# A change to a kernel

A Trainium2 kernel in raw Bass. Each change is traced through the code before it is run; then its result is given, and at the end why.

## The inputs

From the reference program:

~~~python
D_MODEL = 1024
BATCH = 1
SEQ = 256
DEPTH = 2
CTX_LEN = 256
GRID_W = 64
N_MIXERS = 2
N_HEADS = 16
N_KV_HEADS = 4
HEAD_DIM = D_MODEL // N_HEADS
KV_GROUP = N_HEADS // N_KV_HEADS
ROPE_PAIRS_PER_AXIS = HEAD_DIM // 4
ROPE_THETA = 10000.0
Q_BLOCK = 128
CONV_WIDTH = 31
CONV_PAD = CONV_WIDTH // 2
D_FF = (((8 * D_MODEL + 2) // 3 + 255) // 256) * 256
N_CONV_LAYERS = (DEPTH + N_MIXERS - 1) // N_MIXERS
N_ATTN_LAYERS = DEPTH // N_MIXERS
N_MOD = 6
EPS = 1e-6
HEAD_DIM_2 = 64
ROPE_DIMS = HEAD_DIM_2 // 4
ROPE_THETA_2 = 500000.0
CONV_W = 3
CONV_WIDTH_2 = 512
DIFF_HEADS = 4
DIFF_V_DIM = 2 * HEAD_DIM_2
NSA_HEADS = 8
NSA_GROUPS = 2
NSA_HPG = NSA_HEADS // NSA_GROUPS
CMP_BLOCK = 32
CMP_STRIDE = 16
SEL_BLOCK = 64
SEL_TOPK = 16
N_LOCAL_SEL = 2
WINDOW = 512
PHI_HIDDEN = 128
BRANCH_WIDTH = 512
N_BRANCHES = 3
D_FF_2 = 2816
ALPHA = (2 * DEPTH) ** 0.25
BETA = (8 * DEPTH) ** -0.25
LN_EPS = 1e-5
NEG = -1e30
BIG = 1e30
D_IN = sum(COL_SIZES)
def setup_inputs(seed=0):
    out = dict(first_inputs(seed))
    for name, value in second_inputs(seed + 1).items():
        if name != "x":
            out[name + "_2"] = value
    return out
def setup_inputs(seed=0):
    import zlib
    import numpy as np
    out = dict(_drawn_inputs(seed))
    spreads = {}
    factors = {'conv_b_pw1': 8.0,
     'conv_b_dw': 7.356,
     'conv_ln_b': 8.0,
     'conv_b_pw2': 6.771,
     'attn_q_g': 8.0,
     'attn_k_g': 8.0,
     'diff_subln_2': 8.0,
     'nsa_cmp_pos_2': 7.119,
     'ffn_conv_b_2': 6.073}
    for name, (base, spread) in spreads.items():
        noise = np.random.default_rng([zlib.crc32(name.encode()), seed]).standard_normal(out[name].shape)
        drawn = base * np.exp(spread * noise) if base else spread * noise
        out[name] = __import__('jax').numpy.asarray(drawn.astype(out[name].dtype))
    for name, factor in factors.items():
        out[name] = (out[name] * factor).astype(out[name].dtype)
    return out
~~~

## The kernel

This version passes the check below. Parts that the changes do not touch are left out, as marked.

~~~python
import numpy as np
from contextlib import ExitStack
import concourse.bass as bass
from concourse import mybir
F32 = mybir.dt.float32
F32R = mybir.dt.float32r
ACT = mybir.ActivationFunctionType
ALU = mybir.AluOpType
AX = mybir.AxisListType.X
D = 1024
T = 256
FT = 22
PIECE = 1024
# ... lines 14 to 16 left out
AHEAD = NPIECE - 1
NEXT = NPIECE
ALPHA = 4 ** 0.25
HD = 64
SC = HD ** -0.5
# ... lines 22 to 28 stand in the diff
FFN1 = [11, 11]
FIRST = 4
MODS = {"S0": (0, 2, 2), "S1": (1, 2, 2), "C": (4, 4, 1), "N": (8, 2, 1), "F": (10, 3, 1), "A": (13, 3, 1),
        "T0": (16, 4, 1), "T1": (20, 2, 1), "G": (22, 2, 1)}
MOST = 4
# ... lines 34 to 38 left out
def stream_blocks():
# ... lines 40 to 43 left out
    def run(tiles, first, k0=0, kt=8, then=()):
        group(tiles[:first], k0, kt)
        mod(*then)
        for t in tiles[first:]:
            group([t], k0, kt)
    def cols(name, idx, c0, n, width):
        b.extend(("w", name, idx, k * 128, c0, n, width) for k in range(8))
    def mod(*names):
        for name in names:
            for g in mod_groups(name):
                b.extend(("raw", "w_mod", (g // 12,), k * 128, g % 12 * 512, 512, 512) for k in range(8))
    def ffn(up, down, l, parts, then=()):
        j0 = 0
        for n in parts:
            run([(name, (l,), c0 + j * 128) for j in range(j0, j0 + n) for name, c0 in up], FIRST, then=() if j0 else then)
            run([(down, (l,), m * 128) for m in range(8)], FIRST, j0, n)
            j0 += n
    w13 = (("ffn_w1", 0), ("ffn_w3", 0))
    pw1 = [("conv_w_pw1", (0,), (o + j) * 128) for j in range(8) for o in (8, 0)]
    mod("S0")
    group(pw1[:FIRST], 0, 4)
    mod("S1")
# ... lines 66 to 73 stand in the diff
    mod("A")
    run([("attn_wq", (0,), m * 128) for m in range(8)], 1)
    mod("T0", "T1")
    run([("attn_wo", (0,), m * 128) for m in range(8)], FIRST)
    ffn(w13, "ffn_w2", 1, FFN1, ["G"])
    for l in range(2):
        def z(*tiles, first=1):
# ... lines 81 to 100 left out
    out, at = [], 0
# ... lines 102 to 109 left out
    off, at = {}, 0
# ... lines 111 to 125 left out
    off, at = {}, 0
# ... lines 127 to 136 left out
    def sig(self, name, *points):
        if name not in self.sems:
            self.sems[name] = self.make(name)
        self.value[name] = self.value.get(name, 0) + 1
        for p in points:
            assert not self.final or self.point[p] == (name, self.value[name]), p
            assert self.final or p not in self.point, p
            self.point[p] = (name, self.value[name])
        return self.sems[name]
    def on(self, *point):
        if not self.final:
            return None, 0
        name, v = self.point[point]
        return self.sems[name], v
# ... lines 151 to 154 left out
        self.e, self.got = e, {}
    def wait_ge(self, s, v):
        if s is not None and v > self.got.get(id(s), 0):
            self.e.wait_ge(s, v)
            self.got[id(s)] = v
# ... lines 160 to 165 left out
class Slots:
    def __init__(self, ev):
        self.ev, self.bufs, self.turn, self.held, self.until, self.before = ev, {}, {}, {}, {}, {}
    def place(self, stage, name, kind, ids, aps):
        self.bufs[stage, name] = (kind, ids, aps)
        self.turn[stage, name] = 0
# ... lines 172 to 188 left out
    def at(self, key):
        if key not in self.until:
            return next(iter(self.until.values()))[1]
        return self.until[key][1]
def build(nc, wstream, vecs_d, const_d, xin, out):
# ... lines 194 to 204 left out
    blocks = [(at // PIECE, at % PIECE, blk[6], at % PIECE + blk[6] == PIECE, blk[0]) for at, blk in plan]
    ctx = ExitStack()
    with ctx:
        def sb(name, shape, dt=F32):
            return ctx.enter_context(nc.sbuf_tensor(name, shape, dt))
# ... lines 210 to 215 left out
        Y = sb("Y", [128, 4096])
# ... lines 217 to 219 left out
        MA = sb("MA", [128, 2, 4, 2, 8])
# ... lines 221 to 223 left out
        tmpb = sb("tmpb", [128, NTMP, 512])
        rtb = sb("rtb", [128, 2, T])
        def overlay(*specs):
            held = [nc.sbuf_tensor(name, shape, dt) for name, shape, dt in specs]
            got = [h.__enter__() for h in held]
# ... lines 229 to 235 stand in the diff
                       (f"NQ{l}", [128, 4, T], F32), (f"KD{l}", [128, 2, 2, T], F32), (f"VD{l}", [128, 2, 2, 2, 64], F32),
                       (f"YCh{l}", [128, 4, T], F32R), (f"YCl{l}", [128, 4, T], F32R)) for l in range(2)]
        FH = [overlay((f"fh{l}", [128, 16, T], F32R), (f"fl{l}", [128, 16, T], F32R)) for l in range(2)]
        banks = [ctx.enter_context(nc.psum_tensor(f"pb{i}", [128, 512], F32)) for i in range(8)]
        ev = Events(lambda name: ctx.enter_context(nc.semaphore(name)))
        sig, on, now = ev.sig, ev.on, ev.now
# ... lines 242 to 247 left out
        slots = Slots(ev)
        slots.place(0, "pm", "bank", [2, 3, 4, 1, 0], [banks[i][:, :] for i in (2, 3, 4, 1, 0)])
        slots.place(0, "pt", "bank", range(5, 7), [b[:, :] for b in banks[5:7]])
        slots.place(0, "pst", "bank", [7], [banks[7][:, :]])
        slots.place(0, "root", "root", range(3), [SM[:, 218 + 8 * i:226 + 8 * i] for i in range(3)])
        slots.place(0, "small", "small", range(8), [SM[:, 16 + 12 * i:28 + 12 * i] for i in range(8)])
        slots.place(-2, "pm", "bank", range(0, 5), [b[:, :] for b in banks[0:5]])
        slots.place(-2, "pt", "bank", range(5, 7), [b[:, :] for b in banks[5:7]])
        slots.place(-2, "pst", "bank", [7], [banks[7][:, :]])
# ... lines 257 to 269 stand in the diff
        scratch(1.3, sq=[1, 2, 3, 0], accb=[5], accc=[6], xz=[7, 4], s=[8, 9, 10])
        scratch(1.4, row=[0], root=[8, 9], rt=[1, 2, 3, 10], mt=[4, 5, 6, 7])
        scratch(2, hr=[1, 2, 3, 4, 7, 8], hq=[9, 10], wide=[5, 6])
        scratch(3, row=[0], p=[5, 6, 7, 8, 9, 10])
        scratch(4, row=[0], sq=[1, 2, 3], acc=[4], t=[5, 6, 7], s=[8, 9, 10])
        for l in range(2):
            scratch(9 + 10 * l, r=[2, 3, 4, 5, 6, 7, 8, 9, 10])
# ... lines 277 to 284 left out
        def con(name, a=0, b=None, p0=0, p1=128):
            n = dict(CONSTS)[name]
            return CON[p0:p1, coff[name] + a:coff[name] + (n if b is None else b)]
        def vec(name, i=0, n=1):
            return VEC[:, voff[name] + i:voff[name] + i + n]
# ... lines 290 to 305 left out
        def two(ap):
            return ap.rearrange("p (s t) -> p s t", s=2)
# ... lines 308 to 327 left out
        tile_turn, turn_tag = {}, {}
# ... lines 329 to 333 left out
        def on_pool(s):
            tag = turn_tag.get(s, "")
            if s in [tile_turn[key] + 5 for key in (("wo2", 0, 7), ("wo2", 1, 7), ("down2", 0, 1, 7))]:
                return True
            if tag == "wo" and s <= tile_turn["q", 7] + 5:
                return False
            if tag in ("wo", "wo2", "down2"):
                return True
            if tag == "pw1":
# ... lines 343 to 348 stand in the diff
                return s % 3 == 2
            return False
        def sync(e):
            w = Seen(e)
            def load(dst, src, s):
# ... lines 354 to 374 left out
        def tensor(e):
# ... lines 376 to 379 left out
            part = [-2]
            def block(kind):
                raw_ = kind == "raw"
                p, o, width, last, got = queue[raw_][at[raw_]]
# ... lines 384 to 386 left out
            def bank(ring, key, *until):
                for u in slots.take(part[0], ring, key, *until):
                    w.wait_ge(*u)
                return slots.at(key)
# ... lines 391 to 394 left out
            def lin_first(keys, kt, src, n, high, low, until=None, between=lambda k: None, idle=0):
                got = [bank("pm", ("lin",) + key, *(until(key) if until else [("ev",) + key])) for key in keys]
                warm(got[0], idle)
                for k in range(kt):
                    xh, xl = src(k)
# ... lines 400 to 415 left out
                    for ti, key in enumerate(keys):
                        p, last, hi = held[ti]
                        i = e.matmul(got[ti][:, 0:n], hi, xl, start=False, stop=k == kt - 1)
                        points = ([("wdone", p)] if last else []) + ([("lin",) + key] if k == kt - 1 else [])
# ... lines 420 to 422 left out
            def lin(keys, kt, src, n, xon, until=None, between=lambda k: None, idle=0):
                got = [bank("pm", ("lin",) + key, *(until(key) if until else [("ev",) + key])) for key in keys]
                warm(got[0], idle)
                for k in range(kt):
                    for ti, key in enumerate(keys):
# ... lines 428 to 432 left out
                        xh, xl = src(k)
# ... lines 434 to 440 left out
                        points = ([("wdone", p)] if last else []) + ([("lin",) + key] if k == kt - 1 else [])
# ... lines 442 to 448 left out
            def lin_tok(key, kind, n, tiles, src, xon, until):
                got = [bank("pm", ("lin", key, s), *until(s)) for s in range(tiles)]
                for k in range(8):
# ... lines 452 to 455 left out
                    xh, xl = src(k)
# ... lines 457 to 459 left out
                    for s in range(tiles):
# ... lines 461 to 464 left out
                        points = ([("wdone", p)] if last and s == tiles - 1 else []) + ([("lin", key, s)] if k == 7 else [])
                        if points:
                            i.then_inc(sig("pe_lin", *points), 1)
            def mod_half(name, m, half):
# ... lines 469 to 481 left out
                for c in range(4):
# ... lines 483 to 485 left out
                    if c % 2:
                        points = [("wdone", p)] + ([("modmm", name)] if last and c == 3 else [])
# ... lines 488 to 490 left out
            def feed(*names):
                pend.extend((name, m, half) for name in names for m in range(MODS[name][1]) for half in range(2))
            def bite(n):
                for name, m, half in pend[:n]:
                    mod_half(name, m, half)
                del pend[:n]
# ... lines 497 to 508 left out
            def sums(key, tile, b, n, start, stop, point, mat="mean", parts=1):
# ... lines 510 to 514 left out
            def quarters(S, tile, n, start, stop, point):
                b = slots.at(("stat", S))
                for c in range(4):
                    i = e.matmul(b[32 * c:32 * c + 32, 0:n // 4], con("mean", 0, 32), tile[:, c * n // 4:(c + 1) * n // 4],
                                 start=start, stop=stop)
                i.then_inc(sig("pe_stat", point), 1)
# ... lines 521 to 553 left out
            def acc_sums(S, n, until=None):
# ... lines 555 to 558 left out
                w.wait_ge(*on("sq", S, 7))
# ... lines 560 to 581 left out
            def x_sums(R, n, own=range(8)):
                bank("pst", ("stat", R), ("root", R))
                for k in range(8):
                    w.wait_ge(*on("sq", R, k))
# ... lines 586 to 601 left out
            def second(k):
                if k == 0:
                    bite(2)
                if k == 1:
                    bite(1)
                if k == 2:
                    mod_tr()
# ... lines 609 to 649 stand in the diff
                    bank("norm", ("stat", "cz"), ("rec", "cvm"))
# ... lines 651 to 668 stand in the diff
                lin([("pw2", m)], 8, H2, 512, hx("cn"))
            feed("F")
            sums3("y0", "r0", lambda: bite(1))
            widen("y0", 512, ("rdone", "r0", 7), idle=2)
            widen("r0", 512, ("mt", "n1", 7))
# ... lines 674 to 702 left out
            def head_sums(key, n):
                b = bank("pst", ("stat", key), ("root", key))
                w.wait_ge(*on("sq", key))
# ... lines 706 to 740 left out
            def a_scores(n0):
# ... lines 742 to 748 left out
                for t in range(3):
                    for n in (n0, n0 + 1):
                        rows = slice(64 * (n % 2), 64 * (n % 2) + 64)
# ... lines 752 to 802 left out
            for l in range(2):
# ... lines 804 to 814 left out
                def early(i):
# ... lines 816 to 819 left out
                    elif what[0] == "hidden":
                        b = bank("pst", ("hidrow", l), ("hidcopy", l))
                        for kv in range(2):
                            kb3 = slots.at(("kb", l, kv)).rearrange("p (l m) -> p l m", l=16)
                            w.wait_ge(*on("kbp", l, kv))
                            for half in range(2):
# ... lines 826 to 828 left out
                                for k in range(8):
                                    c = k % 4
                                    i_ = e.matmul(b[32 * c:32 * c + 32, 128 * kv:128 * kv + 128], kb3[:, half * 8 + k, :],
# ... lines 832 to 837 left out
                def hidden_sum():
# ... lines 839 to 841 left out
                    for kv in range(2):
                        i_ = e.matmul(b[:, 30 * kv:30 * kv + 30], t[:, 128 * kv:128 * kv + 128], con("blocks", 0, 30),
                                      start=True, stop=True)
                    i_.then_inc(sig("pe_cmp", ("hid", l)), 1)
                def hidden_w2():
# ... lines 847 to 850 left out
                    for g in range(2):
                        i_ = e.matmul(b[0:15, 64 + g * 64:128 + g * 64], gl[:, 30 + g * 15:45 + g * 15],
# ... lines 853 to 950 left out
                def n_values(hp):
# ... lines 952 to 959 left out
                    for br in range(2):
                        for h, y in halves:
                            e.matmul(y, VD[:, 0, br, h // 4, :], two(slots.at(("nT", l, h, br)))[:, 0, :], start=False, stop=False)
                        for h, y in halves:
                            i_ = e.matmul(y[:, 128:T], VD[:, 1, br, h // 4, :], two(slots.at(("nT", l, h, br)))[:, 1, 128:T],
# ... lines 965 to 996 left out
                def centered(F, keys, kt, src, xh, xo):
# ... lines 998 to 1003 left out
                    def token_sums(bk, o, t, start, stop, point):
                        for c in range(4):
                            i_ = e.matmul(bk[32 * c:32 * c + 32, o:o + T // 4], con("mean", 0, 32),
# ... lines 1007 to 1042 left out
        def scalar(e):
            w = Seen(e)
            nxt = [0]
            rows = []
            def hi_to(key, ahead=None):
                for s in range(nxt[0], reach(key, ahead) + 1):
                    p = split_of[s]
                    w.wait_ge(*landed(p))
                    if s >= NPIECE:
                        w.wait_ge(*on("wdone", split_of[s - NPIECE]))
                    e.activation(whi[:, s % NPIECE, :], raw[:, p % NRAW, :], ACT.Copy).then_inc(sig("act_hi", ("hi", p)), 1)
                    nxt[0] = s + 1
            def buf(stage, ring, key, *until):
                for u in slots.take(stage, ring, key, *until):
                    w.wait_ge(*u)
                return slots.at(key)
# ... lines 1059 to 1077 left out
            def acc_square(stage, S, k, src, shape=lambda t: t, last=7):
# ... lines 1079 to 1082 left out
                e.activation(shape(t), src, ACT.Square).then_inc(sig("act_sq", ("sq", S, k)), 1)
            def z_square(stage, S, k, slot):
# ... lines 1085 to 1090 left out
                for s in range(2):
                    i = e.activation(t[:, s * T:(s + 1) * T], Y[:, k * 512 + s * T:k * 512 + (s + 1) * T], ACT.Square,
                                     scale=MA[:, 0, slot, s, k:k + 1])
                i.then_inc(sig("act_sq", ("sq", key, k)), 1)
            def root_y(stage, S, R):
                t = buf(stage, "root", ("root", S), ("spread", S), ("root", R))
                w.wait_ge(*con_in)
                w.wait_ge(*on("sums", S + "c"))
                e.activation(t[:, 0:128], slots.at(("stat", S))[:, 0:128], ACT.Sqrt, bias=con("eps6")).then_inc(
                    sig("act_root", ("root", S)), 1)
            def root_x(stage, S, R):
                t = buf(stage, "root", ("root", R), ("spread", R))
                w.wait_ge(*on("mean2", R))
                e.activation(t[:, 0:128], slots.at(("root", S))[:, 128:256], ACT.Sqrt, bias=con("eps6")).then_inc(
                    sig("act_root", ("root", R)), 1)
            def x_square(R, k, n):
# ... lines 1107 to 1109 left out
                e.activation(two(t) if n == 512 else t[:, 0:T], src, ACT.Square).then_inc(sig("act_sq", ("sq", R, k)), 1)
            def modulated(S, l, shift, segs, k):
                t = slots.at(("mt", S, k))
                w.wait_ge(*on("mod", l, 2 * shift + k // 4))
                w.wait_ge(*on("mt", S, k))
                for s in range(segs):
                    i = e.activation(Hh[:, k * 512 + s * T:k * 512 + (s + 1) * T], t[:, s * T:(s + 1) * T], ACT.Identity,
                                     bias=mvec(l, shift, s, k))
# ... lines 1118 to 1120 left out
            e.activation(csz[:, :, 2 * MOST - 2:2 * MOST], vec("c", 0, 16).rearrange("p (s k) -> p k s", s=2), ACT.Silu).then_inc(
# ... lines 1122 to 1127 left out
            e.activation(XM[:, :], slots.at(("stat", "x0"))[:, 0:128], ACT.Copy).then_inc(sig("act_root", ("xm",)), 1)
# ... lines 1129 to 1131 left out
            for k in range(8):
                modulated("n0", 0, 0, 2, k)
                if k == 0:
                    hi_to(("pw1", 0), -2)
                if k == 3:
                    row(1, "S1")
                    hi_to(("pw1", 0), -1)
# ... lines 1139 to 1168 stand in the diff
            w.wait_ge(*on("sums", "cv"))
            e.activation(t[:, 256:384], slots.at(("stat", "cz"))[:, 0:128], ACT.Square).then_inc(sig("act_root", ("cm2",)), 1)
            w.wait_ge(*on("cvar"))
            e.activation(t[:, 0:128], t[:, 0:128], ACT.Sqrt, bias=con("eps6")).then_inc(sig("act_root", ("root", "cv")), 1)
            preload(ACT.Silu)
            for k in range(8):
                t = slots.at(("ct", k))
                w.wait_ge(*on("ct", k))
                e.activation(t, t, ACT.Silu, bias=vec("conv_ln_b", k), scale=vec("conv_ln_g", k)).then_inc(
                    sig("act_x", ("csl", k)), 1)
                w.wait_ge(*on("csl", k))
                e.activation(H2(k)[0], t, ACT.Copy).then_inc(sig("act_x", ("xh", "cn", k)), 1)
                if k == 1:
                    row(1, "N")
            for m in range(8):
# ... lines 1184 to 1190 left out
                e.activation(y, slots.at(("lin", "pw2", m)), ACT.Identity, bias=vec("conv_b_pw2", m)).then_inc(
# ... lines 1192 to 1209 left out
            def ffn(l, parts, n, Yk, stage):
                j0 = 0
                for pi, cnt in enumerate(parts):
                    def hidden(j):
# ... lines 1214 to 1216 left out
                        e.activation(hid(l, j - j0, n)[0], slots.at(("fs", l, j))[:, 0:n], ACT.Copy).then_inc(
# ... lines 1218 to 1635 left out
        def vector(e):
            w = Seen(e)
            nxt = [0]
            def lo_to(key, ahead=None):
                for s in range(nxt[0], reach(key, ahead) + 1):
                    nxt[0] = s + 1
                    if on_pool(s):
                        continue
                    p = split_of[s]
                    i = s % NPIECE
                    w.wait_ge(*on("hi", p))
                    e.tensor_tensor(wlo[:, i, :], raw[:, p % NRAW, :], f32(whi[:, i, :]), ALU.subtract).then_inc(
                        sig("dve_lo", ("lo", p)), 1)
            def buf(stage, ring, key, *until):
                for u in slots.take(stage, ring, key, *until):
                    w.wait_ge(*u)
                return slots.at(key)
# ... lines 1653 to 1662 left out
                e.tensor_tensor(acc, acc, slots.at(("sq", S, k))[:, 0:n], ALU.add).then_inc(sig("dve_acc", *points), 1)
# ... lines 1664 to 1770 left out
            def residual_norm(stage, R, S, l0, slot0, N, l1, slot1, shift, ready=None):
# ... lines 1772 to 1795 left out
                def mt(k):
# ... lines 1797 to 1804 left out
                    i.then_inc(sig("dve_x", ("mt", N, k)), 1)
                def low(k):
                    t = slots.at(("mt", N, k))
                    w.wait_ge(*on("xh", N, k))
# ... lines 1809 to 1812 left out
                    i.then_inc(sig("dve_x", ("xl", N, k)), 1)
                rt(0)
                w.wait_ge(*on("rt", R, 0))
                e.tensor_tensor(X[:, 0:2, 0, :], X[:, 0:2, 0, :], two(slots.at(("rt", R, 0))), ALU.add).then_inc(
# ... lines 1817 to 1842 left out
            def first_norm(k):
                if k == 1:
                    lo_to(("pw1", 0), -2)
                if k == 3:
                    mod_add("S1")
                    mod_scale(0, 0, 1, 0, 1.0, 4, 8)
                if k in (4, 6):
                    lo_to(("pw1", 0), k // 2 - 3)
# ... lines 1851 to 1857 stand in the diff
                    u = U[:, k, :, i:i + T]
                    wt = vec("conv_w_dw", i * 8 + k)
                    points = [("tap", k, i)] + ([("cv", k)] if i == CONVW - 1 else [])
                    if i == 0:
                        w.wait_ge(*on("u", k))
                        c = e.tensor_scalar(y, u, wt, vec("conv_b_dw", k), ALU.mult, ALU.add)
                    else:
                        w.wait_ge(*on("tap", k, i - 1))
                        c = e.scalar_tensor_tensor(out=y, in0=u, scalar=wt, in1=y, op0=ALU.mult, op1=ALU.add)
                    c.then_inc(sig("dve_conv", *points), 1)
                del taps[:n]
            for j in range(8):
# ... lines 1870 to 1873 left out
                w.wait_ge(*on("ev", "pw1", 2 * j))
                w.wait_ge(*on("lin", "pw1", 2 * j + 1))
                e.scalar_tensor_tensor(out=U[:, j, :, PAD:PAD + T], in0=two(slots.at(("lin", "pw1", 2 * j + 1))),
                                       scalar=vec("conv_b_pw1", j), in1=two(t), op0=ALU.add, op1=ALU.mult).then_inc(
# ... lines 1878 to 1881 left out
            def shift(k):
                y = Y[:, k * 512:(k + 1) * 512]
                w.wait_ge(*on("shift"))
                w.wait_ge(*on("cv", k))
                e.tensor_tensor(y, y, slots.at("shift"), ALU.subtract).then_inc(sig("dve_y", ("fin", k)), 1)
            tap(20)
# ... lines 1888 to 1903 stand in the diff
            e.tensor_tensor(t[:, 0:128], slots.at(("stat", "cv"))[:, 0:128], t[:, 256:384], ALU.subtract).then_inc(
                sig("dve_rec", ("cvar",)), 1)
            w.wait_ge(*on("root", "cv"))
            e.reciprocal(t[:, 0:128], t[:, 0:128]).then_inc(sig("dve_rec", ("rec", "cv")), 1)
            w.wait_ge(*on("rec", "cv"))
            e.tensor_tensor(t[:, 128:256], z, t[:, 0:128], ALU.mult).then_inc(sig("dve_rec", ("rec", "cvm")), 1)
            def conv_lo(k):
# ... lines 1911 to 1917 stand in the diff
                w.wait_ge(*on("spread", "cvm"))
                w.wait_ge(*on("ctm", k))
                e.tensor_tensor(t, t, slots.at(("spread", "cvm")), ALU.subtract).then_inc(sig("dve_x", ("ct", k)), 1)
            conv_scaled(0)
# ... lines 1922 to 1939 left out
            def ffn(l, parts, n, Yk):
                j0 = 0
                for pi, cnt in enumerate(parts):
                    def low(j):
                        hi, lo = hid(l, j - j0, n)
                        w.wait_ge(*on("hidh", l, j))
                        e.tensor_tensor(lo, slots.at(("fs", l, j))[:, 0:n], f32(hi), ALU.subtract).then_inc(
# ... lines 1947 to 2113 left out
            for l in range(2):
# ... lines 2115 to 2240 left out
                        e.tensor_tensor(s3[:, par:8:2, :], slots.at(("cs", l, qt, par))[:, 0:60].rearrange("p (h n) -> p h n", h=4),
                                        con("cmpadd", qt * 15, qt * 15 + 15).rearrange("p (o n) -> p o n", o=1).broadcast_to((128, 4, 15)),
                                        ALU.add).then_inc(sig("dve_cmp", ("cadd", l, qt, par)), 1)
# ... lines 2244 to 2351 left out
                            e.tensor_tensor(mg, mg, t2, ALU.add).then_inc(sig("dve_y", ("mgadd" if br == 1 else "mg", l, m)), 1)
# ... lines 2353 to 2356 left out
                def centered(F, keys, then):
# ... lines 2358 to 2360 left out
                    def less(m):
                        points = [("cent", l, F, m)] + ([("less4", l, F)] if m == 3 else [])
                        e.tensor_tensor(ysl(m), ysl(m), s, ALU.subtract).then_inc(sig("dve_y", *points), 1)
# ... lines 2364 to 2369 left out
                    part = slots.at(("mean4", l, F))[:, T:2 * T]
# ... lines 2371 to 2411 left out
                    e.tensor_tensor(ds, ds, ysl(7), ALU.add).then_inc(sig("dve_y", ("ldsum", l, F)), 1)
# ... lines 2413 to 2423 left out
                        e.tensor_tensor(ysl(k), ysl(k), db, ALU.subtract).then_inc(sig("dve_y", ("lessd", l, F, k)), 1)
# ... lines 2425 to 2453 left out
                for pi, cnt in enumerate(FFN1):
# ... lines 2455 to 2461 left out
                        e.tensor_tensor(FH[l][1][:, j - j0, :], slots.at(("cv", l, j))[:, T:2 * T], f32(FH[l][0][:, j - j0, :]),
                                        ALU.subtract).then_inc(sig("dve_hid", ("fl", l, j)), 1)
                    for j in range(j0, j0 + cnt):
                        t = slots.at(("cv", l, j))
                        for s in range(2):
                            key = ("up2", l, j, s)
                            bk = slots.at(("lin",) + key)
                            cv = t[:, s * T:(s + 1) * T]
# ... lines 2470 to 2472 left out
                            e.scalar_tensor_tensor(out=cv[:, 1:T], in0=bk[:, 0:T - 1], scalar=vec("ffn_conv_w_2", c + 44),
                                                   in1=cv[:, 1:T], op0=ALU.mult, op1=ALU.add).then_inc(sig("dve_hid", ("cv1", l, j, s)), 1)
                            w.wait_ge(*on("cv1", l, j, s))
                            e.scalar_tensor_tensor(out=cv[:, 2:T], in0=bk[:, 0:T - 2], scalar=vec("ffn_conv_w_2", c),
                                                   in1=cv[:, 2:T], op0=ALU.mult, op1=ALU.add).then_inc(
# ... lines 2478 to 2498 left out
        def gpsimd(e):
            w = Seen(e)
            nxt = [0]
            def lo_to(key, ahead=None):
                for s in range(nxt[0], reach(key, ahead) + 1):
                    nxt[0] = s + 1
                    if not on_pool(s):
                        continue
                    p = split_of[s]
                    i = s % NPIECE
                    w.wait_ge(*on("hi", p))
                    for c in range(0, PIECE, 256):
                        last = e.tensor_tensor(wlo[:, i, c:c + 256], raw[:, p % NRAW, c:c + 256], f32(whi[:, i, c:c + 256]),
                                               ALU.subtract)
                    last.then_inc(sig("pool_lo", ("lo", p)), 1)
            def residual(R, segs):
                for k in (1, 3, 5, 7):
                    t = slots.at(("rt", R, k))
                    xs = X[:, 0:2, k, :] if segs == 2 else X[:, 0, k, :]
                    w.wait_ge(*on("rt", R, k))
                    e.tensor_tensor(xs, xs, two(t) if segs == 2 else t[:, 0:T], ALU.add).then_inc(sig("pool_x", ("x", R, k)), 1)
            e.memset(csz[:, :, :], 0.0).then_inc(sig("pool_pad", ("zero",)), 1)
            e.memset(U[:, :, :, 0:PAD], 0.0)
# ... lines 2522 to 2542 stand in the diff
                    e.tensor_tensor(X[:, 0:2, k, :], X[:, 0:2, k, :], two(slots.at(("rt", R, k))), ALU.add).then_inc(
                        sig("pool_x", ("x", R, k)), 1)
            added("r0")
            added("r1")
# ... lines 2547 to 2549 left out
            for m in range(2):
                for x, point in ((K1h, "k1h"), (K1l, "k1l")):
                    w.wait_ge(*on(point, m))
                    for o in (0, 64):
                        points = [("k1s", m)] if o and point == "k1l" else []
                        e.tensor_copy(x[64 - o:128 - o, 2 * m + 1, :], f32(x[o:o + 64, 2 * m, :])).then_inc(sig("pool_q", *points), 1)
# ... lines 2556 to 2564 left out
            for l in range(2):
                st = 10 + 10 * l
                KD = MIX[l][4]
                for br in range(2):
# ... lines 2569 to 2574 left out
                    for o in (0, 64):
                        points = [("kds", l, br)] if o else []
                        e.tensor_copy(KD[64 - o:128 - o, br, 1, :], KD[o:o + 64, br, 0, :]).then_inc(sig("pool_q", *points), 1)
# ... lines 2578 to 2612 left out
        for engine in (tensor, scalar, vector, gpsimd, sync):
# ... lines 2614 to 2632 left out
def const_array():
# ... lines 2634 to 2657 left out
    put("causal", np.concatenate([np.zeros((128, 128)), np.where(i[None, :] <= i[:, None], 0.0, -1e30)], 1))
    ok = np.concatenate([(np.arange(15) * 16 + 31)[None, :] <= (q * 128 + i)[:, None] for q in range(2)], 1)
    put("cmpok", ok.astype(np.float32))
    put("cmpadd", np.where(ok, 0.0, -1e30))
    put("eps6", np.full((128, 1), 1e-6))
# ... lines 2663 to 2670 stand in the diff
    def put(name, m):
        v[:m.shape[0], off[name]:off[name] + m.shape[1]] = m
    def cols(x):
        return np.asarray(x).reshape(-1, 128).T
    for name in ("c", "c_ctx", "b_mod", "norm_g", "conv_b_dw", "conv_ln_g", "conv_ln_b",
# ... lines 2676 to 2689 left out
def stream_array(a):
    plan, total = stream_plan()
    w = np.zeros((total // PIECE, 128, PIECE), np.float32)
    for at, (kind, name, idx, r0, c0, n, width) in plan:
        dst = w[at // PIECE, :, at % PIECE:at % PIECE + n]
        src = np.asarray(a[name])[idx]
        rows = src[r0:r0 + 128]
# ... lines 2697 to 2705 left out
def kernel(**inputs):
# ... lines 2707 to 2718 left out
    aps = [nc.dram_tensor(n, v.shape, F32, kind="ExternalInput").ap() for n, v in arrays.items()]
# ... lines 2720 to 2722 left out
    got = np.asarray(r.results[0]["out"])
    return np.ascontiguousarray(got.T)[None]
~~~

## The check

Each version is built for the chip and then run in the instruction-level simulator with its race detector on. The run must end, and the outputs must be finite and agree with the reference within bounds. A version can fail by a data race, a semaphore race, a deadlock, NaN or inf, wrong values, a read of memory that it has not written, or a refusal by the build. The simulator fills memory that was never written with NaN and refuses most reads of bytes that still belong to an earlier tile.

## Change 1, to the kernel above

~~~diff
--- before.py
+++ after.py
@@ -22,7 +22,11 @@
 LAM_INIT = [0.8 - 0.6 * float(np.exp(-0.3 * l)) for l in range(2)]
 CONVW = 31
 PAD = 15
-CONV_DVE = (0, 1, 2, 3)
+CONV_DVE = (0, 1, 3, 4)
+CONV_SIDE = 2
+CONV_PE = 5
+NPE = 8 - CONV_PE
+DVE_TAPS = {0: 31, 1: 31, 3: 31, 4: 31}
 CHUNK = 8
 CHUNKS = [(i, min(CHUNK, CONVW - i)) for i in range(0, CONVW, CHUNK)]
 FFN0 = [8, 7, 7]
@@ -66,8 +70,7 @@
     group(pw1[:FIRST], 4, 4)
     for t in pw1[FIRST:]:
         group([t])
-    mod("C")
-    run([("conv_w_pw2", (0,), m * 128) for m in range(8)], FIRST, then=["N"])
+    run([("conv_w_pw2", (0,), m * 128) for m in range(8)], FIRST, then=["C", "N"])
     ffn(w13, "ffn_w2", 0, FFN0, ["F"])
     run([("attn_wk", (0,), m * 128) for m in range(2)], 2)
     cols("attn_wv", (0,), 0, 256, 256)
@@ -229,7 +232,7 @@
             for h in reversed(held):
                 h.__exit__(None, None, None)
             return got
-        U, DG = overlay(("U", [128, 8, 2, 286], F32), ("DG", [128, 3, 4, CHUNK, 32], F32))
+        U, DG = overlay(("U", [128, 8, 2, 286], F32), ("DG", [128, 3, NPE, CHUNK, 32], F32))
         HID = [overlay((f"hid_h{l}", [128, 4096], F32R), (f"hid_l{l}", [128, 4096], F32R)) for l in range(2)]
         K1h, K1l, V1 = overlay(("K1h", [128, 4, 512], F32R), ("K1l", [128, 4, 512], F32R), ("V1", [128, 4, 4, 64], F32))
         MIX = [overlay((f"DQ{l}", [128, 4, T], F32), (f"DK{l}", [128, 4, T], F32), (f"DV{l}", [128, 2, 512], F32),
@@ -257,13 +260,15 @@
         slots.place(-1, "pm", "bank", [0], [banks[0][:, :]])
         slots.place(-1, "mods", "bank", [1], [banks[1][:, :]])
         slots.place(-1, "norm", "bank", [2, 3], [b[:, :] for b in banks[2:4]])
-        slots.place(-1, "conv", "bank", range(4, 8), [b[:, :] for b in banks[4:8]])
+        slots.place(-1, "conv", "bank", range(5, 8), [b[:, :] for b in banks[5:8]])
         slots.place(0, "dg", "dg", range(3), [DG[:, i, :, :, :] for i in range(3)])
         slots.place(0, "rt", "rt", range(2), [rtb[:, i, :] for i in range(2)])
         def scratch(stage, **rings):
             for name, ids in rings.items():
                 slots.place(stage, name, "tmp", ids, [tmpb[:, i, :] for i in ids])
         scratch(1, row=[0], sq=[1, 2, 3], acc=[4], t=[5, 6, 7], s=[8, 9, 10])
+        scratch(1.02, tp=[5, 6, 7], part=[4])
+        scratch(1.06, ct=[5, 6, 7])
         scratch(1.1, sq=[1, 2, 3, 0], acc=[4], accb=[5], accc=[6], xz=[7, 10], root=[8, 9])
         scratch(1.2, rt=[1, 2, 3, 10], mt=[4, 5, 6, 7])
         scratch(1.25, row=[0])
@@ -343,6 +348,8 @@
                 return s > 5 and s % 3 == 0
             if tag == "q":
                 return s % 3 != 2
+            if s in (tile_turn["pw1", 15] + 3, tile_turn["pw1", 15] + 4):
+                return True
             if tag in ("z", "ya", "gate", "mz", "mb"):
                 return s % 3 == 0
             if tag == "up2":
@@ -609,41 +616,43 @@
             singles([("pw1", 2 * j + s) for j in range(8) for s in range(2)], FIRST, 8, H2, 512, hh("n0"), hx("n0"), between=second, idle=3)
             feed("C")
             part[0] = -1
-            got = [bank("conv", ("conv", r), ("fin", 4 + r)) for r in range(4)]
+            got = [bank("conv", ("conv", ct), ("fin", CONV_PE + ct)) for ct in range(NPE)]
             def norm_sums(k, first, last):
                 w.wait_ge(*on("fin", k))
                 quarters("cz", Y[:, k * 512:(k + 1) * 512], 512, first, last, ("zsum", k))
                 w.wait_ge(*on("sq", "cv", k))
                 quarters("cv", slots.at(("sq", "cv", k)), 512, first, last, ("sums", "cv") if last else ("xsum", "cv", k))
+            bank("norm", ("stat", "cs"), ("root", "cs"))
+            w.wait_ge(*on("cv", 0))
+            quarters("cs", Y[:, 0:512], 512, True, False, ("zsum", "cs"))
+            w.wait_ge(*on("cv", 1))
+            quarters("cs", Y[:, 512:1024], 512, False, True, ("sums", "cs"))
             w.wait_ge(*on("pad"))
-            for ct in range(4):
-                w.wait_ge(*on("u", 4 + ct))
             for i_ in range(CONVW + 1):
                 c, q = i_ // CHUNK, i_ % CHUNK
                 w.wait_ge(*on("dg", c))
                 if i_ == CONVW:
                     w.wait_ge(*on("shift"))
                 dg = DG[:, c % 3, :, :, :]
-                for ct in range(4):
+                for ct in range(NPE):
+                    if i_ == 0:
+                        w.wait_ge(*on("u", CONV_PE + ct))
                     for r in range(4):
                         rows = slice(32 * r, 32 * r + 32)
-                        src = U[rows, 4 + ct, :, i_:i_ + T] if i_ < CONVW else two(slots.at("shift")[rows, :])
-                        i = e.matmul(two(got[r][32 * ct:32 * ct + 32, :]), dg[rows, ct, q, :], src, start=i_ == 0, stop=i_ == CONVW)
-                if i_ == CONVW:
-                    i.then_inc(sig("pe_conv", ("dgused", c), *[("conv", r) for r in range(4)]), 1)
-                elif q == CHUNK - 1:
-                    i.then_inc(sig("pe_conv", ("dgused", c)), 1)
+                        to = 32 * ((r + ct) % 4)
+                        src = U[rows, CONV_PE + ct, :, i_:i_ + T] if i_ < CONVW else two(slots.at("shift")[rows, :])
+                        i = e.matmul(two(got[ct][to:to + 32, :]), dg[rows, ct, q, :], src, start=i_ == 0, stop=i_ == CONVW)
+                    if i_ == CONVW:
+                        i.then_inc(sig("pe_conv", ("conv", ct), *([("dgused", c)] if ct == NPE - 1 else [])), 1)
+                    elif q == CHUNK - 1 and ct == NPE - 1:
+                        i.then_inc(sig("pe_conv", ("dgused", c)), 1)
+                if i_ == 24:
+                    feed("N")
                 if i_ % 3 == 2 and i_ < 30:
                     bite(1)
                     if i_ == 29:
                         mod_tr("mods")
-                if i_ == 8:
-                    bank("norm", ("stat", "cs"), ("root", "cs"))
-                    w.wait_ge(*on("cv", 0))
-                    quarters("cs", Y[:, 0:512], 512, True, False, ("zsum", "cs"))
-                    w.wait_ge(*on("cv", 1))
-                    quarters("cs", Y[:, 512:1024], 512, False, True, ("sums", "cs"))
-                if i_ == 13:
+                if i_ == 3:
                     w.wait_ge(*on("root", "cs"))
                     widen("cs", 512, ("shift",), ring="norm")
                 if i_ == 24:
@@ -651,18 +660,16 @@
                     bank("norm", ("stat", "cv"), ("cvar",))
                     norm_sums(0, True, False)
                     norm_sums(1, False, False)
-            feed("N")
-            norm_sums(2, False, False)
-            norm_sums(3, False, False)
+            for k in range(2, CONV_PE):
+                norm_sums(k, False, False)
             bite(1)
-            for k in range(4, 8):
+            for k in range(CONV_PE, 8):
                 norm_sums(k, False, k == 7)
             bite(1)
             part[0] = 0
             r = slots.at(("root", "cv"))
             widen("cv", 512, ("ctm", 7), r=r[:, 0:128], idle=2)
             widen("cvm", 512, ("ct", 7), r=r[:, 128:256])
-            bite(2)
             lin_first([("pw2", m) for m in range(FIRST)], 8, H2, 512, hh("cn"), hx("cn"))
             mod_tr("pst")
             for m in range(FIRST, 8):
@@ -1139,30 +1146,50 @@
                 if k == 4:
                     hi_to(("pw1", 0), 0)
             w.wait_ge(*rest_in)
+            side = [(CONV_SIDE, i) for i in range(CONVW)] + [(k, i) for k in CONV_DVE for i in range(DVE_TAPS[k], CONVW)]
+            def side_taps(n):
+                for k, i in side[:n]:
+                    wt = vec("conv_w_dw", i * 8 + k)
+                    w.wait_ge(*on("u", k))
+                    u = U[:, k, :, i:i + T]
+                    if k == CONV_SIDE and i == 0:
+                        e.activation(two(Y[:, k * 512:(k + 1) * 512]), u, ACT.Identity, bias=vec("conv_b_dw", k), scale=wt).then_inc(
+                            sig("act_tap", ("side", k, i)), 1)
+                    elif i == DVE_TAPS.get(k):
+                        t = buf(1.02, "part", ("part", k), ("cv", k))
+                        e.activation(two(t), u, ACT.Copy, scale=wt).then_inc(sig("act_tap", ("side", k, i)), 1)
+                    else:
+                        t = buf(1.02, "tp", ("tp", k, i), ("added", k, i))
+                        e.activation(two(t), u, ACT.Copy, scale=wt).then_inc(sig("act_tap", ("side", k, i)), 1)
+                del side[:n]
             for j in range(8):
                 hi_to(("pw1", 2 * j))
+                if j > 2:
+                    side_taps(3)
                 t = buf(1, "s", ("sg", j), ("ev", "pw1", 2 * j + 1))
                 w.wait_ge(*on("lin", "pw1", 2 * j))
                 e.activation(t, slots.at(("lin", "pw1", 2 * j)), ACT.Sigmoid, bias=vec("conv_b_pw1", 8 + j)).then_inc(
                     sig("act_ev", ("ev", "pw1", 2 * j)), 1)
                 hi_to(("pw1", 2 * j + 1))
+                if j > 2:
+                    side_taps(3)
             def conv_square(k):
                 t = buf(1, "sq", ("sq", "cv", k), ("sums", "cv") if k == 7 else ("xsum", "cv", k))
                 w.wait_ge(*on("fin", k))
-                e.activation(t, Y[:, k * 512:(k + 1) * 512], ACT.Square).then_inc(sig("act_sq", ("sq", "cv", k)), 1)
+                i = e.activation(t, Y[:, k * 512:(k + 1) * 512], ACT.Square)
+                i.then_inc(sig("act_sq", ("sq", "cv", k)), 1)
             preload(ACT.Sqrt)
             t = buf(1, "s", ("root", "cs"), ("spread", "cs"))
             w.wait_ge(*on("sums", "cs"))
             e.activation(t[:, 0:128], slots.at(("stat", "cs"))[:, 0:128], ACT.Copy, scale=4.0).then_inc(
                 sig("act_root", ("root", "cs"), ("rec", "cs")), 1)
-            t = buf(1, "s", "shift", ("conv", 3), ("fin", 3))
+            t = buf(1, "s", "shift", ("conv", NPE - 1), ("fin", 4), ("fin", CONV_SIDE))
             w.wait_ge(*on("spread", "cs"))
             e.activation(t, slots.at(("spread", "cs")), ACT.Copy).then_inc(sig("act_ev", ("shift",)), 1)
+            side_taps(len(side))
             conv_square(0)
             conv_square(1)
-            hi_to(("pw1", 15), 1)
             row(1, "C")
-            hi_to(("pw1", 15), 4)
             for k in range(2, 8):
                 conv_square(k)
             t = buf(1, "s", ("root", "cv"), ("spread", "cvm"))
@@ -1851,7 +1878,8 @@
             modulated("n0", "x0", 0, 0, 0, 2, first_norm)
             w.wait_ge(*rest_in)
             w.wait_ge(*on("pad"))
-            taps = [(k, i) for pair in (CONV_DVE[c:c + 2] for c in range(0, len(CONV_DVE), 2)) for i in range(CONVW) for k in pair]
+            taps = [(k, i) for pair in (CONV_DVE[c:c + 2] for c in range(0, len(CONV_DVE), 2)) for i in range(CONVW) for k in pair
+                    if i < DVE_TAPS[k]]
             def tap(n=1):
                 for k, i in taps[:n]:
                     y = two(Y[:, k * 512:(k + 1) * 512])
@@ -1888,16 +1916,21 @@
             shift(0)
             shift(1)
             tap(len(taps))
-            shift(2)
+            for k in CONV_DVE:
+                if DVE_TAPS[k] < CONVW:
+                    y = Y[:, k * 512:(k + 1) * 512]
+                    w.wait_ge(*on("tap", k, DVE_TAPS[k] - 1))
+                    w.wait_ge(*on("added", k, CONVW - 1))
+                    e.tensor_tensor(y, y, slots.at(("part", k)), ALU.add).then_inc(sig("dve_conv", ("cv", k)), 1)
             shift(3)
-            lo_to(("pw1", 15), 2)
+            shift(4)
             mod_add("C")
-            for r in range(4):
-                w.wait_ge(*on("conv", r))
-                e.tensor_scalar(Y[:, (4 + r) * 512:(5 + r) * 512], slots.at(("conv", r)), vec("conv_b_dw", 4 + r), None,
-                                ALU.add).then_inc(sig("dve_y", ("fin", 4 + r)), 1)
+            for ct in range(NPE):
+                k = CONV_PE + ct
+                w.wait_ge(*on("conv", ct))
+                e.tensor_scalar(Y[:, k * 512:(k + 1) * 512], slots.at(("conv", ct)), vec("conv_b_dw", k), None,
+                                ALU.add).then_inc(sig("dve_y", ("fin", k)), 1)
             mod_scale(0, 1, 2, 1, 0.0)
-            lo_to(("pw1", 15), 4)
             t = slots.at(("root", "cv"))
             z = slots.at(("stat", "cz"))[:, 0:128]
             w.wait_ge(*on("cm2"))
@@ -1911,7 +1944,7 @@
                 w.wait_ge(*on("xh", "cn", k))
                 e.tensor_tensor(H2(k)[1], slots.at(("ct", k)), f32(H2(k)[0]), ALU.subtract).then_inc(sig("dve_x", ("xl", "cn", k)), 1)
             def conv_scaled(k):
-                t = buf(1, "t", ("ct", k), ("xl", "cn", k))
+                t = buf(1.06, "ct", ("ct", k), ("xl", "cn", k))
                 w.wait_ge(*on("spread", "cv"))
                 e.tensor_tensor(t, Y[:, k * 512:(k + 1) * 512], slots.at(("spread", "cv")), ALU.mult).then_inc(
                     sig("dve_x", ("ctm", k)), 1)
@@ -2522,21 +2555,47 @@
             e.memset(U[:, :, :, PAD + T:], 0.0).then_inc(sig("pool_pad", ("pad",)), 1)
             w.wait_ge(*rest_in)
             w.wait_ge(*con_in)
-            for c, (i0, n) in enumerate(CHUNKS):
-                if c == 3:
-                    lo_to(("pw1", 15), 0)
+            def diagonals(c):
+                i0, n = CHUNKS[c]
                 for u in slots.take(0, "dg", ("dg", c), ("dgused", c)):
                     w.wait_ge(*u)
                 dg = DG[:, c % 3, :, :, :]
                 taps = vec("conv_w_dw", i0 * 8, n * 8).rearrange("p (q k) -> p q k", k=8)
-                for ct in range(4):
+                for ct in range(NPE):
                     i = e.tensor_tensor(dg[:, ct, 0:n, :],
                                         con("blocks").rearrange("p (o m) -> p o m", o=1).broadcast_to((128, n, 32)),
-                                        taps[:, :, 4 + ct:5 + ct].broadcast_to((128, n, 32)), ALU.mult)
+                                        taps[:, :, CONV_PE + ct:CONV_PE + ct + 1].broadcast_to((128, n, 32)), ALU.mult)
                 if n < CHUNK:
-                    i = e.tensor_scalar(dg[:, :, n, :], con("blocks").rearrange("p (o m) -> p o m", o=1).broadcast_to((128, 4, 32)),
+                    i = e.tensor_scalar(dg[:, :, n, :], con("blocks").rearrange("p (o m) -> p o m", o=1).broadcast_to((128, NPE, 32)),
                                         -1.0, None, ALU.mult)
                 i.then_inc(sig("pool_dg", ("dg", c)), 1)
+            side = [(CONV_SIDE, i) for i in range(CONVW)] + [(k, i) for k in CONV_DVE for i in range(DVE_TAPS[k], CONVW)]
+            def side_adds(n):
+                for k, i in side[:n]:
+                    first = 0 if k == CONV_SIDE else DVE_TAPS[k]
+                    if i > first:
+                        y = Y[:, k * 512:(k + 1) * 512] if k == CONV_SIDE else slots.at(("part", k))
+                        w.wait_ge(*on("side", k, i))
+                        w.wait_ge(*(on("added", k, i - 1) if i > first + 1 else on("side", k, first)))
+                        points = [("added", k, i)] + ([("cv", k)] if k == CONV_SIDE and i == CONVW - 1 else [])
+                        e.tensor_tensor(y, y, slots.at(("tp", k, i)), ALU.add).then_inc(sig("pool_tap", *points), 1)
+                del side[:n]
+            for c in range(3):
+                diagonals(c)
+            for j in range(8):
+                lo_to(("pw1", 2 * j))
+                if j > 2:
+                    side_adds(3)
+                lo_to(("pw1", 2 * j + 1))
+                if j > 2:
+                    side_adds(3)
+            side_adds(1 if len(side) < 8 else 8)
+            diagonals(3)
+            side_adds(len(side))
+            y = Y[:, CONV_SIDE * 512:(CONV_SIDE + 1) * 512]
+            w.wait_ge(*on("shift"))
+            w.wait_ge(*on("cv", CONV_SIDE))
+            e.tensor_tensor(y, y, slots.at("shift"), ALU.subtract).then_inc(sig("pool_tap", ("fin", CONV_SIDE)), 1)
             def added(R):
                 for k in range(1, 8):
                     w.wait_ge(*on("rt", R, k))
@@ -2663,8 +2722,9 @@
     put("eps5", np.full((128, 1), 1e-5))
     return c
 def block_order():
-    i = np.arange(512)
-    return np.concatenate([i, 512 + 128 * (i % 128 // 32) + 32 * (i // 128) + i % 32])
+    i = np.arange(128 * CONV_PE)
+    o = np.arange(128 * NPE)
+    return np.concatenate([i, 128 * CONV_PE + 128 * (o // 128) + 32 * ((o % 128 // 32 + o // 128) % 4) + o % 32])
 def vec_array(a):
     off, n = vec_plan()
     v = np.zeros((128, n), np.float32)
~~~

### Trace

1. Hunks in order.
- Constants: `CONV_DVE = (0, 1, 3, 4)`, tile 2 is the side tile, tiles 5..7 go to PE, `NPE` = 3, every `DVE_TAPS` entry is 31.
- Stream: `C` moves from before pw2 to after the first four pw2 tiles.
- `DG` shrinks from 4 to 3 tiles. The conv ring becomes banks 5..7. Scratch rings `tp` [5,6,7], `part` [4] and `ct` [5,6,7] appear at stages 1.02 and 1.06.
- `on_pool` claims turns pw1,15 +3 and +4.
- Tensor: bank per tile with rotated quadrants, earlier `cs` sums, earlier `feed("N")`, one `bite(2)` removed.
- Scalar: side products, new `shift` releases, two `hi_to` calls removed.
- Vector: a new tap list, shifts of 3 and 4, three `fin` tiles, two `lo_to` calls removed, ring `ct`.
- Pool: diagonals split, per-tile `lo_to`, side adds, `fin` of tile 2. Last, `block_order`.

2. Does the rotation match the parameters? The PE reads block r of U tile 5+ct and writes quadrant (r+ct)%4 of bank ct. `block_order` gives position block b of tile ct the channel block (b+ct)%4. If the order gathered output channels, ct=1 would fail: output quadrant 0 holds source block 3, while the formula names 1. If it gathers pw1 columns and tap weights, U block b holds channel block (b+1)%4 and the output lands in quadrant (b+1)%4, so the output is canonical. The line `for name in ("c", "c_ctx", "b_mod", "norm_g", "conv_b_dw", "conv_ln_g", "conv_ln_b",` handles output-side vectors in a loop with other plain vectors, which fits the input-side reading. The actual uses of `block_order` are left out. The old permutation was its own inverse, so only the printed loop favours one direction.

3. PSUM flags. Bank ct, quadrant q receives exactly one r, with `start` at i_=0 and `stop` at 31. The Trainium skill's PSUM page limits a zero region to bank × written quadrants, so four groups in different quadrants do not clear one another. At i_=31, c=3 and q=7; the chunk has n=7, and `dg[:, :, n, :]` holds -1 for all three tiles. Shapes are (128,3,32) on both sides.

4. Norm ring on banks 2 and 3: `cs` takes 2, its spread 3, `cz` 2, `cv` 3, in the old order. Moving the `cs` sums ahead of the conv makes PE wait for `cv` 0 and 1. Vector reaches these no later than `tap(20)`, before `shift(0)`. The old code did the same 62 taps for the pair 0,1 there, so no PE conv result is needed. At i_=3 PE waits for `root cs`, which scalar produces after `sums cs`; the spread then yields `shift`, first read by PE at i_=31.

5. Could vector reach a tap of tile 4 before its `u` inside the j loop? The in-loop count is left out. The new second pair is (3,4) where the old one was (2,3), so only an in-loop count above 62 would matter.

6. Side products. Scalar issues 3+3 taps for j=3..7, which is 30, then one more after `shift`. At j=3: `hi_to` of pw1 6, then `u` 2, which needs pw1 5 only. Tap 0 writes Y tile 2; taps 1, 2, 3 take slots 5, 6, 7. Tap 4 reuses slot 5 after `added` 1. Pool add 1 comes after `lo_to` of pw1 6, whose hi pieces are already issued. A middle trip, j=5 first half: taps 12..14 need adds 9..11, placed after pool's `lo_to` of pw1 9, whose hi pieces also precede. Last: tap 30 needs `added` 27, and pool issues add 30 by `side_adds(1)`. No cycle appears.

7. Ordering on Y tile 2: add 1 waits `side` 1 and `side` 0; each later add waits the previous `added`. This explicit wait also satisfies the GPSIMD page's caution on consecutive Pool instructions. Scalar does not wait on `pad`, yet reads U columns 0..14. Vector executes `w.wait_ge(*on("pad"))` before writing any `u`, and scalar waits on `u`, so the order is transitive.

8. Diagonals: chunks 0..2 fill three slots. Chunk 3 waits `dgused` 0, signalled at i_=7 by ct=2. Pool add 30 precedes it and needs scalar past `shift`, which needs only i_=3. PE asks for chunk 3 at 24. No circular wait.

9. Shift lifetime: readers are PE (`conv` 2), vector (`fin` 4 is its last), and pool (`fin` 2). All three are listed in `until`. `part` is never taken, since all counts are 31. `ct` reuses 5..7 only in a later stage, so the previous holder's `added` should be waited on; the body of `Slots.take` is left out.

10. Modulation counts. `C` has 4×2=8 halves, bitten at i_=2,5,...,23. `feed("N")` comes at 24; N has 4 halves: 26, 29, and the two later `bite(1)`. Removing `bite(2)` balances. Does N hold the bank that `mod_tr("mods")` needs at 29? If `mod_half` took ring `mods`, N would hold bank 1 unfinished and hang PE. But bites also occur after `part[0] = 0`, where no `mods` ring is placed, while `pm` exists in every stage. That points to bank 0 for halves and bank 1 for the transpose. N then waits for row C, which scalar issues after squares 0 and 1; those need `shift` and vector and, through tap 30 before them, pool's `added` 27.

11. Stream against splitting. Pieces now run pw1, four pw2 pieces, 16 of C, 8 of N, then pw2 4..7. If pw2's first pieces were not split before the conv, C could starve for raw slots. If the default reach extended to +5, scalar would wait for a piece behind C and N before giving `root cs`, a hang. `reach` is left out. Previously, default reach at pw1 15 already had to stop before C, since explicit reaches 1 and 4 followed later; a stop at the next intervening modulation would now include +1..+4. Pool's new turns +3 and +4 agree with that, and vector skips exactly those, so each lo has one writer.

12. Operands: `ACT.Copy` with a [128,1] scale is in the form the ScalarE page allows (scale as pointer). Pool touches only SBUF. The vector `fin` reads one PSUM input.

13. Forecast: a pass is more likely. The riskiest access is Y tile 2 shared by scalar, pool and PE, closed by `w.wait_ge(*(on("added", k, i - 1) if i > first + 1 else on("side", k, first)))` and `fin` 2. The remaining risks are a hang from unseen `reach` or `mod_half`, then wrong values from the permutation direction.

Verdict before the run: it passes the check (chance of passing: 72 in 100).

### Result

The version passed the check. It also gave the right result on a Trainium2 chip.

## Why change 1 passed

A near version failed with a data race:

~~~text
PsumBankConflict: PSUM bank conflict (core 0): Activation READ(pb5) and the earlier DVE READ(pb5) both use PSUM bank 5, partitions 0-31, and nothing orders them: the earlier instruction is DVE instruction #197 and engine Activation is only synchronized with DVE instructions through #195.
[cut]
~~~

From that version to this one:

~~~diff
--- before.py
+++ after.py
@@ -617,5 +617,5 @@
             feed("C")
             part[0] = -1
-            got = [bank("conv", ("conv", ct), ("fin", CONV_PE + ct), ("sq", "cv", CONV_PE + ct)) for ct in range(NPE)]
+            got = [bank("conv", ("conv", ct), ("fin", CONV_PE + ct)) for ct in range(NPE)]
             def norm_sums(k, first, last):
                 w.wait_ge(*on("fin", k))
@@ -1176,10 +1176,6 @@
             def conv_square(k):
                 t = buf(1, "sq", ("sq", "cv", k), ("sums", "cv") if k == 7 else ("xsum", "cv", k))
-                if k < CONV_PE:
-                    w.wait_ge(*on("fin", k))
-                    i = e.activation(t, Y[:, k * 512:(k + 1) * 512], ACT.Square)
-                else:
-                    w.wait_ge(*on("conv", k - CONV_PE))
-                    i = e.activation(t, slots.at(("conv", k - CONV_PE)), ACT.Square, bias=vec("conv_b_dw", k))
+                w.wait_ge(*on("fin", k))
+                i = e.activation(t, Y[:, k * 512:(k + 1) * 512], ACT.Square)
                 i.then_inc(sig("act_sq", ("sq", "cv", k)), 1)
             preload(ACT.Sqrt)
~~~

The easiest break is two engines reading one conv bank. `slots.place(-1, "conv", "bank", range(5, 8)` puts tile 5 (ct 0) in bank 5. There the vector engine runs its `e.tensor_scalar(... slots.at(("conv", ct)) ...)`, which signals `("fin", k)`.

In the near version `conv_square`, for tiles 5 to 7, waited for `on("conv", k - CONV_PE)` instead of `on("fin", k)` and squared the PSUM bank itself. PE's signal releases both readers at once. The message reports that: Activation READ(pb5) against DVE READ(pb5), partitions 0-31, with DVE instruction #197 while Activation was synchronized only through #195. The pair is likely `conv_square(5)` and that `tensor_scalar` for ct 0.

The passing version has `w.wait_ge(*on("fin", k))` and reads `Y[:, k * 512:(k + 1) * 512]` in SBUF. In the printed code scalar no longer reads the conv results from PSUM, so the vector engine is their only reader there. The wait also orders the read after the write of Y. The bank's release on `("fin", CONV_PE + ct)` alone is then enough.

The rule comes from the message and from the Trainium skill's PSUM page: two engines on one bank and quadrant collide, reads against reads included.

The trace in hindsight. The pass was reached without the decisive point: step 12 says the "Pool touches only SBUF" and counts one PSUM input for the vector `fin`, but no step asks which other engine reads banks 5 to 7. Step 13 puts the main risk on Y tile 2, a real new sharing, which its quoted wait and `fin` 2 order.

Steps 2, 5, 9, 10 and 11 rested on left-out lines: the use of `block_order`, the in-loop tap count, `Slots.take`, `mod_half` and `reach`. The pass settles the doubts about the permutation direction and about a hang in the simulator, and the chip's result was right too. It does not show how those unprinted bodies work.

To carry over. When a kernel evacuates a PSUM bank on one engine and another engine needs the same values, list every reader of that bank and check that a wait orders them, or that the second reads the SBUF copy after the first engine's signal.
